# A change to a kernel

A Trainium2 kernel in raw Bass. Each change is traced through the code before it is run; then its result is given, and at the end why.

## The inputs

From the reference program:

~~~python
D_MODEL = 1024
BATCH = 1
SEQ = 512
DEPTH = 1
D_MIX = D_MODEL
ATTN_WIDTH = D_MIX // 2
SSM_WIDTH = D_MIX - ATTN_WIDTH
QK_NOPE_DIM = 128
QK_ROPE_DIM = 64
V_HEAD_DIM = 128
N_ATTN_HEADS = ATTN_WIDTH // V_HEAD_DIM
Q_RANK = D_MODEL // 4
KV_RANK = D_MODEL // 8
ROPE_THETA = 10000.0
Q_BLOCK = 128
SSM_GROUP_CH = 16
SSM_GROUPS = SSM_WIDTH // SSM_GROUP_CH
SSM_STATE = 64
DT_MIN = 1e-3
DT_MAX = 1e-1
EPS = 1e-6
SPLITS = (Q_RANK, KV_RANK, QK_ROPE_DIM, ATTN_WIDTH, SSM_WIDTH, SSM_WIDTH)
D_IN = sum(SPLITS)
DEPTH_2 = 2
HEAD_DIM = 64
N_NSA_HEADS = 8
N_NSA_KV = 2
NSA_GROUP = N_NSA_HEADS // N_NSA_KV
N_FOX_HEADS = 8
MIX_WIDTH = (N_NSA_HEADS + N_FOX_HEADS) * HEAD_DIM
N_BRANCH = 3
CMP_LEN = 32
CMP_STRIDE = 16
CMP_HIDDEN = 256
SEL_BLOCK = 64
SEL_TOPK = 16
WINDOW = 512
SEL_Q_BLOCK = 32
ROPE_THETA_2 = 500000.0
ROPE_DIMS = HEAD_DIM // 4
D_FF = 4 * D_MODEL
NORM_EPS = 1e-6
NEG_INF = -1e30
FORCED_SCORE = 1e4
NSA_Q_COLS = N_NSA_HEADS * HEAD_DIM
def setup_inputs(seed=0):
    out = dict(first_inputs(seed))
    for name, value in second_inputs(seed + 1).items():
        if name != "x":
            out[name + "_2"] = value
    return out
def setup_inputs(seed=0):
    import zlib
    import numpy as np
    out = dict(_drawn_inputs(seed))
    spreads = {}
    factors = {'s5_lam_re': 200.0,
     'b_glu': 8.0,
     'b_nsa_gate_2': 36.326,
     'cmp_pos_k_2': 8.0,
     'cmp_b1_k_2': 64.0,
     'cmp_b2_k_2': 200.0,
     'cmp_b1_v_2': 8.0,
     'cmp_b2_v_2': 6.528,
     's5_lam_im': 24.896,
     's5_log_dt': 26.168,
     's5_b_re': 34.376,
     's5_b_im': 34.432,
     's5_c_re': 34.008,
     's5_c_im': 34.472}
    for name, (base, spread) in spreads.items():
        noise = np.random.default_rng([zlib.crc32(name.encode()), seed]).standard_normal(out[name].shape)
        drawn = base * np.exp(spread * noise) if base else spread * noise
        out[name] = __import__('jax').numpy.asarray(drawn.astype(out[name].dtype))
    for name, factor in factors.items():
        out[name] = (out[name] * factor).astype(out[name].dtype)
    return out
~~~

## The kernel

This version passes the check below. Parts that the changes do not touch are left out, as marked.

~~~python
from contextlib import ExitStack
from collections import namedtuple
import numpy as np
import concourse.bass as bass
from concourse import mybir
F32 = mybir.dt.float32
F32R = mybir.dt.float32r
I32 = mybir.dt.int32
ALU = mybir.AluOpType
ACT = mybir.ActivationFunctionType
AX_X = mybir.AxisListType.X
P = 128
SEQ = 512
D = 1024
# ... lines 15 to 26 left out
HD = 64
# ... lines 28 to 40 left out
NPJ, NPM = 24, 6
FG, NG = 8, NF // 8
J_OUT, J_MLP = NPJ, NPJ + KD
# ... lines 44 to 146 left out
def build(nc, a, out, first=True, second=True):
    names = (
        "x_in0 x_in1 x_in2 x_in3 rows_in consts_in small_in postgain_in wring0 wring1 wring2 wring3 wring4 wring5 wring6 wring7 "
        "cols_ps cols_ready const_set "
        "sq rstd xn xT x_gained x_hi hT w_hi w_lo x_new out_ps post_sq post_y post_rstd "
        "proj proj_sb perm rot rot_cos gate_e gate "
# ... lines 153 to 160 left out
    with ExitStack() as ctx:
        sem = namedtuple("Semaphores", names)(*[ctx.enter_context(nc.semaphore("s_" + n)) for n in names])
# ... lines 163 to 166 left out
        psum = ctx.enter_context(nc.psum_tensor("ps", [P, 8, 512], F32))
        ps = [psum[:, b, :] for b in range(8)]
# ... lines 169 to 173 left out
        ident, swap2 = sb("ident", P), sb("swap2", P)
        tri, cos2, sin2 = sb("tri", SEQ), sb("cos2", SEQ), sb("sin2", SEQ)
# ... lines 176 to 178 left out
        postg = sb("postg", D)
# ... lines 180 to 192 left out
        mn, rs, rg = sb("mn", 4), sb("rs", NU), sb("rg", 3, 8)
        cmn, csum = sb("cmn", NH), sb("csum", NH)
        BIGW = 28672
        at_BIG = nc.sbuf_base
        BIG = sb("BIG", BIGW)
        def parts(name, byte, *free):
            return nc.alloc_sbuf_tensor_at(name, [P, *free], F32R, offset=byte)
        HT_R, WR_R = parts("HT_R", at_HT, KD, SEQ), parts("WR_R", at_WR, NS, 1024)
        def carve(at, *shape):
            n = int(np.prod(shape))
            assert at + n <= BIGW, (at, n)
            v = BIG[:, at:at + n]
            if len(shape) == 2:
                v = v.rearrange("p (a b) -> p a b", b=shape[1])
            if len(shape) == 3:
                v = v.rearrange("p (a b c) -> p a b c", b=shape[1], c=shape[2])
            return v
        qT, qrT = carve(0, 4, SEQ), carve(2048, 4, SEQ)
        ksT, kwT = carve(4096, 2, SEQ), carve(5120, 2, SEQ)
        fq, fk = carve(6144, NH, SEQ), carve(10240, NH, SEQ)
        vn, fv = carve(14336, T, 256), carve(15360, T, 512)
        U_HI = [parts(f"U_HI{i}", at_BIG + 4 * n, 1792) for i, n in enumerate((0, 1792, 24576))]
        U_LO = [parts(f"U_LO{i}", at_BIG + 4 * n, 1792) for i, n in enumerate((4096, 5888, 26368))]
        U_ALL = [BIG[:, n:n + 1792] for n in (4096, 5888, 26368)]
        A21_ = carve(3584, 2, 256)
        uT_hi, uT_lo = parts("uT_hi", at_BIG, FG, SEQ), parts("uT_lo", at_BIG + 4 * 4096, FG, SEQ)
        Y = carve(8192, T, D)
        A0 = 21504
        xn = carve(A0, 2, D)
        junk = carve(A0 + 2048, D)
        relu = [carve(7680, SEQ), nc.alloc_sbuf_tensor_at("relu1", [P, SEQ], F32, offset=at_ff + 4 * 1024)[:]]
        UP_HI = [parts("UP_HI0", at_ff, 1024), parts("UP_HI1", at_postg, 1024)]
        H11, H2 = ([parts(f"{n}{i}", at_BIG + 4 * (at + w * i), w) for i in range(2)] for n, at, w in (("H11", 28160, 256), ("H2", 14336, 512)))
        T_ALL = [carve(12288, 1024), carve(15360, 1024)]
        quarter = lambda t, half: Y[:, 2 * t:2 * t + 2, 512 * half:512 * half + 512]
        Z = [carve(A0, 2, 512), quarter(0, 0), quarter(1, 0), quarter(0, 1), quarter(1, 1), carve(A0 + 1024, 2, 512), carve(A0 + 2048, 2, 512)]
        HL_IN = [carve(17408, KD, SEQ), parts("HL_IN", at_BIG + 4 * 17408, KD, SEQ)]
        HL_MLP = [carve(17408, KD, SEQ), parts("HL_MLP", at_BIG + 4 * 17408, KD, SEQ)]
        WH_FIRST = parts("WH_FIRST", at_BIG + 4 * 6144, 8, 1024)
        WH_LAST = parts("WH_LAST", at_BIG + 4 * (A0 + 3072), 4, 1024)
        WH_MLP = [parts(f"WH_MLP{i}", at_BIG + 4 * n, 1024) for i, n in enumerate((12288, 13312, 15360, 16384))]
        WH_N1 = parts("WH_N1", at_BIG + 4 * (A0 + 4608), 4, 2, 288)
        WH_OUT = parts("WH_OUT", at_BIG, 6, 1024)
        WH_OUT6, WH_OUT7 = parts("WH_OUT6", at_BIG + 4 * 14336, 1024), parts("WH_OUT7", at_BIG + 4 * 6144, 1024)
        HL_MIX = [carve(17408, KD, SEQ), parts("HL_MIX", at_BIG + 4 * 17408, KD, SEQ)]
# ... lines 238 to 243 stand in the diff
        E = [carve(A0 + 5120, LP, 2 * NCMP), carve(A0 + 5120 + LP * 2 * NCMP, LP, 2 * NCMP)]
        PR = [carve(A0 + 3072, 2, SEQ), carve(A0 + 4096, 2, SEQ), carve(A0, 2, SEQ)]
        PT = carve(A0 + 5120, 4, SEQ)
        CS, CP = carve(A0, NH, 32), carve(A0 + 256, KVG, P)
        CX = carve(A0 + 512, KVG, P)
        CO = carve(A0 + 1024, NH // 2, SEQ)
        R_PRE1, R_QN, R_KVN, R_AO, R_SO = 0, 8, 10, 11, 15
        R_NORM, R_B1, R_POS, R_B2K, R_BF = 19, 51, 59, 123, 125
        def t_blocks(w, n):
            return w.rearrange("(k p) c -> p k c", p=P)[:, :, n[0]:n[1]]
        def down_count(l, half, i):
            return 8 * l + 4 * half + i + 1
        def step_done(l, n):
            return 7 * (NSTEP * l + n + 1)
        units = []
        def unit(name, slots, pieces, sema, value):
            units.append(Unit(name, slots, pieces, (sema, value)))
        def colblock(name, w, c, n, sema, value):
            unit(name, 1, [((0, n), t_blocks(w, (c, c + n)))], sema, value)
        def quad(name, pieces, sema, value):
            unit(name, 4, pieces, sema, value)
        if first:
            one_units(a, unit, colblock, quad, t_blocks, sem)
        B1 = int(first)
        if second:
            for l in range(DEPTH):
                w = a["w_in_2"][l]
                at = 0
                pieces = []
                for c, n in ((C_VS, P), (C_VW, P), (C_GATE, NGATE), (C_FF, 8)):
                    pieces.append(((at, n), t_blocks(w, (c, c + n))))
                    at += n
                pj = lambda n: NPJ * l + n + 1
                quad(f"n1_{l}", pieces, sem.proj, pj(3))
                for i, c in enumerate((C_KC, C_VC, C_KS, C_KW)):
                    colblock(f"t{4 + i}_{l}", w, c, P, sem.proj, pj(4 + i))
                for i, kind in enumerate("kv"):
                    w1 = a[f"cmp_w1_{kind}_2"][l]
                    unit(f"w1{kind}_{l}", 4, [(None, w1.rearrange("(k p) c -> p k c", p=P))], sem.hid_ps, 2 * l + i + 1)
                for i in range(4):
                    colblock(f"t{8 + i}_{l}", w, C_Q + P * i, P, sem.proj, pj(8 + i))
                quad(f"n2_{l}", [((0, 512), t_blocks(w, (C_FV, C_FV + 512)))], sem.proj, pj(15))
                for i in range(8):
                    colblock(f"t{16 + i}_{l}", w, C_FQ + P * i, P, sem.proj, pj(16 + i))
                for half in range(2):
                    quad(f"wo{half}_{l}", [((0, 512), t_blocks(a["w_out_2"][l], (512 * half, 512 * half + 512)))], sem.out_ps,
                         8 * (B1 + l) + 6 + 2 * half)
                def up_unit(f):
                    colblock(f"up{f}_{l}", a["w_up_2"][l], P * f, P, sem.up_ps, NF * l + f + 1)
                def step_units(d, sweep):
                    for i in range(2):
# ... lines 295 to 299 left out
                        unit(f"st{n}_{l}", 1, pieces, sem.prod, step_done(l, n))
# ... lines 301 to 310 left out
                for half in range(2):
                    for i in range(4):
                        f = F_PLAIN + 2 * i
                        wd = a["w_down_2"][l][P * f:P * f + 2 * P, 512 * half:512 * half + 512]
                        unit(f"dn{4 * half + i}_{l}", 1, [(None, wd.rearrange("(k p) c -> p k c", p=P))],
# ... lines 316 to 337 left out
        def split_of(j):
# ... lines 339 to 342 left out
            if j < NPJ:
                return f"t{j}", 0, None
            return f"wo{(j - J_OUT) // 4}", (j - J_OUT) % 4, None
        def parts_of(l, j):
            name, i, width = split_of(j)
            u = by_name[f"{name}_{l}"]
            if j < NPJ:
# ... lines 350 to 356 left out
        def split_hi(act, l, j):
            u, hi, lo, whole = parts_of(l, j)
            act.wait_ge(wring[u.slot], u.landed)
            if 8 <= j < 12:
                act.wait_ge(sem.proj, NPJ * l + 4)
            elif 12 <= j < 16:
                act.wait_ge(sem.proj, NPJ * l + j - 7)
            elif 20 <= j < NPJ:
                act.wait_ge(sem.proj, NPJ * l + j - 3)
# ... lines 366 to 370 left out
        def split(pe, l, j):
            pe.wait_ge(sem.w_lo, NSPLIT * l + j + 1)
            _, hi, lo, _ = parts_of(l, j)
            return hi, lo
        def up_parts(l, f):
            u = by_name[f"up{f}_{l}"]
            hi = WH_MLP[f] if f < 4 else UP_HI[f % 2]
            return u, hi[:], WR_R[:, u.slot, :], WR[:, u.slot, :]
        def up_hi(act, l, f):
            u, hi, lo, whole = up_parts(l, f)
            act.wait_ge(wring[u.slot], u.landed)
            if f == 5:
                act.wait_ge(sem.post_y, 8 * (B1 + 2 * l + 1))
# ... lines 384 to 390 left out
        def down_parts(l, i):
            u = by_name[f"dn{i}_{l}"]
# ... lines 393 to 405 left out
        def set_free(queue, l, n):
            if n < 2:
                queue.wait_ge(sem.up_ps, NF * l + 2 * n + 2)
            else:
                queue.wait_ge(sem.prod, step_done(l, n - 2))
        def step_hi(act, l, n):
            u, i = by_name[f"st{n}_{l}"], n % 2
# ... lines 413 to 418 left out
        def step_sums(dve, l, n):
            u, t = by_name[f"st{n}_{l}"], T_ALL[n % 2]
# ... lines 421 to 426 left out
        def step_lo(dve, l, n):
            u, i = by_name[f"st{n}_{l}"], n % 2
# ... lines 429 to 437 left out
        def step_right(l, n, b):
            u, i = by_name[f"st{n}_{l}"], n % 2
# ... lines 440 to 481 left out
        def norm_evacuate_one(engine, queue, t, half):
            i = 2 * t + half
            queue.wait_ge(sem.xT, i + 1)
# ... lines 485 to 506 left out
        def norm_hi(act, v, low, t):
            for i in (2 * t, 2 * t + 1):
                hi, _, whole = norm_parts(low, i)
# ... lines 510 to 543 left out
        def post_gained(dve, w, e):
# ... lines 545 to 548 left out
            nc.vector.tensor_tensor(Y[:, t, 512 * half:512 * half + 512], ps[post_bank(w, t, half)][:],
                                    postg[:, 512 * half:512 * half + 512], ALU.mult).then_inc(sem.post_y, 1)
        def post_add(dve, w, t):
            dve.wait_ge(sem.post_rstd, T * w + t + 1)
            dve.wait_ge(sem.post_y, 8 * w + order_of(w).index((t, 1)) + 1)
# ... lines 554 to 620 left out
        def dve_link(ins, eng=nc.vector):
            chains["dve"] += 1
            ins.then_inc(sem.dve_chain, 1)
            eng.wait_ge(sem.dve_chain, chains["dve"])
# ... lines 625 to 632 left out
        if first:
# ... lines 634 to 636 left out
            ZN = postg[:].rearrange("p (a n) -> p a n", a=2)
# ... lines 638 to 661 left out
            C8, S8 = (v[:].rearrange("p (g n) -> p g n", n=L) for v in (cos2, sin2))
# ... lines 663 to 1523 left out
        PAIRS = [(kind, j) for j in range(NH // 2) for kind in ("sel", "win")] + [("fox", j) for j in range(NH // 2)]
        def score_parts(l):
            return (3 * H1 + 1 if first else 0) + 6 * l
        def group_of(u):
            pair = u // 4
            return pair // 2 if pair < NH else pair - NH // 2
        def last_unit(group):
            return 8 * group + 7 if group < NH // 2 else 4 * (group + NH // 2) + 3
        def q_of(kind, h, t):
            tok = slice(P * t, P * t + P)
            if kind == "fox":
                return fq[0:HD + 2, h, tok]
            o = HD * (h % 2)
            return qrT[o:o + HD, h // 2, tok]
        def k_of(kind, h, n):
            if kind == "fox":
                return fk[0:HD + 2, h, 0:n]
            o = HD * (h % 2)
            return {"sel": ksT, "win": kwT}[kind][o:o + HD, h // 4, 0:n]
        def v_of(kind, h, b):
            if kind == "fox":
                return fv[:, b, HD * h:HD * h + HD]
            o = {"sel": 0, "win": P}[kind] + HD * (h // 4)
            return vn[:, b, o:o + HD]
        t_of = lambda u: T - 1 - u % 4
        def two_pe(pe, l):
            v = 1 + 2 * l
            w0 = B1 + 2 * l
            def bank_free(n):
                if n >= 8:
                    pe.wait_ge(sem.proj_sb, NPJ * l + n - 3)
            def wide_product(bank, j, low, tok=slice(0, SEQ)):
                w = split(pe, l, j)
                for k in range(KD):
                    last = product(bank[:, tok], [v[:, P * k:P * k + P] for v in w],
                                   [v[:, k, tok] for v in (HT_R, low[1])], k == 0, k == KD - 1)
                return last
            def natural(n, t, name, width):
                bank_free(n)
                for k in range(KD):
                    w = split(pe, l, (0 if name == "n1" else 12) + k // 2)
                    if name != "n1":
                        w = [v.rearrange("p (k c) -> p k c", c=512) for v in w]
                    x = [v[:, k, P * t:P * t + P] for v in (HT_R, HL_IN[1])]
                    last = product(proj_bank(n)[:, 0:width], x, [v[:, k % 2, :] for v in w], k == 0, k == KD - 1)
                last.then_inc(sem.proj, 1)
# ... lines 1570 to 1582 stand in the diff
                    pe.wait_ge(sem.cs_o, T * l)
                wv = block_of(f"w1{'kv'[i]}_{l}", pe, CMP_HID)
                for j in range(2):
                    for k in range(LP):
                        last = nc.tensor.matmul(ps[6 + i][:, 64 * j:64 * j + 2 * NCMP], wv[:, k, P * j:P * j + P],
                                                E[i][:, k, :], start=(k == 0), stop=(k == LP - 1))
                last.then_inc(sem.hid_ps, 1)
            def compressed():
                pe.wait_ge(sem.hid, 4 * l + 2)
                for j in range(2):
                    last = nc.tensor.matmul(ps[6][:, 0:2 * NCMP], w2k[:, l, j, :], hidk[:, j, 0:2 * NCMP],
                                            start=(j == 0), stop=(j == 1))
                last.then_inc(sem.kc_ps, 1)
                pe.wait_ge(sem.hid_rep, l + 1)
                for g in range(KVG):
                    for j in range(2):
                        last = nc.tensor.matmul(ps[7][:, HD * g:HD * g + HD], hidr[:, j, g, :, :].rearrange("p r n -> p (r n)"),
                                                w2v[:, l, j, :], start=(j == 0), stop=(j == 1))
                last.then_inc(sem.vc_ps, 1)
            def forget_transpose():
                pe.wait_ge(sem.proj_sb, NPJ * l + 4)
                if l:
                    pe.wait_ge(sem.vc, l)
                for t in range(T):
                    last = nc.tensor.transpose(ps[7][0:8, P * t:P * t + P], gf[:, t, NGATE:NGATE + 8], ident[:])
                last.then_inc(sem.ff_T, 1)
            def cmp_scores(t):
                if t == 0:
                    pe.wait_ge(sem.kc, l + 1)
                    pe.wait_ge(sem.rot, NPM * (l + 1))
                else:
                    pe.wait_ge(sem.cs_p, T * l + t)
                for j in range(4):
                    last = nc.tensor.matmul(ps[4][:, HD * j:HD * j + HD], qT[:, j, P * t:P * t + P],
                                            kcBD[:, j // 2, :, :].rearrange("p o n -> p (o n)"), start=True, stop=True)
                last.then_inc(sem.cs_ps, 1)
            def cmp_transpose(t):
                pe.wait_ge(sem.cs_p, T * l + t + 1)
                if t:
                    pe.wait_ge(sem.cs_pT, T * l + t)
                for g in range(KVG):
                    last = nc.tensor.transpose(ps[5][:, P * g:P * g + P], CP[:, g, :], ident[:])
                last.then_inc(sem.cs_pT_ps, 1)
            def cmp_values(t):
                pe.wait_ge(sem.cs_pT, T * l + t + 1)
                if t == 0:
                    pe.wait_ge(sem.vc, l + 1)
                    pe.wait_ge(sem.kc, l + 1)
                else:
                    pe.wait_ge(sem.cs_o, T * l + t)
                for j in range(NH // 2):
                    h = 2 * (j % 2)
                    last = nc.tensor.matmul(ps[6][:, P * j:P * j + P], vBD[:, j // 2, h:h + 2, :].rearrange("p h d -> p (h d)"),
                                            CX[:, j // 2, :], start=True, stop=True)
                last.then_inc(sem.cs_o_ps, 1)
            for n in range(4):
                pe.wait_ge(sem.hT, 8 * v + 2 * n + 2)
                natural(n, n, "n1", 288)
                if n < 2:
                    norm_transpose(pe, v, n + 2)
            transposed(4)
            transposed(5)
# ... lines 1645 to 1667 stand in the diff
                if t < T:
                    cmp_scores(t)
                if 1 <= t <= T:
                    cmp_transpose(t - 1)
                if 2 <= t <= T + 1:
                    cmp_values(t - 2)
            def scores(u):
                kind, j = PAIRS[u // 4]
                t = t_of(u)
                if u == 0:
                    pe.wait_ge(sem.rot, NPM * (l + 1))
                    pe.wait_ge(sem.proj_sb, NPJ * l + 22)
                elif u == 1:
                    pe.wait_ge(sem.proj_sb, NPJ * (l + 1))
                elif u == 4 * NH:
                    pe.wait_ge(sem.aug_ones, l + 1)
                    pe.wait_ge(sem.ff_rows, 32 * (l + 1))
                if u < 4 * NH:
                    if u % 8 == 0:
                        pe.wait_ge(sem.score_lo, score_parts(l) + 3 + u // 8)
                    m, n, tok = ("sel", "win").index(kind), max(P * (t + 1), 256), slice(P * t, P * t + P)
                    for o in range(2):
                        if u >= 2:
                            pe.wait_ge(sem.s_exp, NU * l + 2 * (u - 2) + o + 1)
                        nc.tensor.matmul(s_bank(u, o)[:, 0:n], Q_HL[2 * j + o][:, tok], K_HI[m][:, j // 2, 0:n], start=True, stop=False)
                    for o in range(2):
                        nc.tensor.matmul(s_bank(u, o)[:, 0:n], Q_HL[2 * j + o][HD:P, tok], K_LO[2 * m + j // 2][HD:P, 0:n],
                                         start=False, stop=True).then_inc(sem.s_ps, 1)
                    return
                for o in range(2):
                    if u >= 2:
                        pe.wait_ge(sem.s_exp, NU * l + 2 * (u - 2) + o + 1)
                    h = 2 * j + o
                    nc.tensor.matmul(s_bank(u, o)[:, 0:P * (t + 1)], q_of(kind, h, t), k_of(kind, h, P * (t + 1)),
                                     start=True, stop=True).then_inc(sem.s_ps, 1)
            def turned_copied(u):
                pe.wait_ge((sem.pT_dve, sem.pT_act)[u % 2], NU2 // 2 * l + u // 2 + 1)
            def probabilities_turn(u):
                if u == 0:
                    pe.wait_ge(sem.cs_o, T * (l + 1))
                if u:
                    turned_copied(u - 1)
                for o in range(2):
                    pe.wait_ge(sem.p_scaled, NU * l + 2 * u + o + 1)
                    for b in range(t_of(u) + 1):
# ... lines 1713 to 1756 left out
            def up(f, tok=slice(0, SEQ)):
                pe.wait_ge(sem.w_lo, NSPLIT * l + up_number(f) + 1)
                _, hi, lo, _ = up_parts(l, f)
# ... lines 1760 to 1823 left out
            def down_right(i, half):
                pe.wait_ge(sem.w_lo, NSPLIT * l + J_DOWN + 4 * half + i // 2 + 1)
                _, hi, lo, _ = down_parts(l, 4 * half + i // 2)
# ... lines 1827 to 1854 left out
        def two_act(act, l, post_gain):
            v = 1 + 2 * l
            w0 = B1 + 2 * l
# ... lines 1858 to 1861 left out
            def evacuate(n):
                act.wait_ge(sem.proj, NPJ * l + n + 1)
# ... lines 1864 to 1872 left out
                elif n < 8:
                    last = copy(kraw[:, n - 6, :], src[:])
                elif n < 12:
                    last = copy(qT[:, n - 8, :], src[:], -SCALE2)
# ... lines 1877 to 1882 left out
                last.then_inc(sem.proj_sb, 1)
            def k_hi(m):
                act.wait_ge(sem.rot, NPM * l + m + 1)
                for g in range(KVG):
                    for o in range(2):
                        last = copy(K_HI[m][HD * o:HD * o + HD, g, :], kraw[HD * g:HD * g + HD, m, :])
                last.then_inc(sem.score_hi, 1)
            def q_hi(j):
                if j == 0:
                    act.wait_ge(sem.rot, NPM * (l + 1))
# ... lines 1893 to 1895 left out
                if j == 3:
                    act.wait_ge(sem.post_y, 8 * w0)
# ... lines 1898 to 1959 left out
            for u in range(NU2 + 4):
# ... lines 1961 to 1978 left out
                if u == 36:
                    act.wait_ge(sem.s_ps, NU * l + 4 * NH * 2)
                    post_gain(w0, a["g_post_mix_2"][l:l + 1, :])
# ... lines 1982 to 1987 left out
            mix_to_norm_act(act, w0, mixed(B1 + l), HL_MLP, lambda i: up_hi(act, l, i))
# ... lines 1989 to 2036 left out
                unit_done(c + 1)
                if d + 1 < NST:
                    pair_hi(2 * d + 2)
                up_hi(act, l, c + 3)
                if d + 1 < NST:
                    pair_hi_sums(2 * d + 2)
            for f in range(F_PLAIN + 2, NF):
                unit_done(f)
                if f + 2 < NF:
                    up_hi(act, l, f + 2)
                else:
                    down_hi(act, l, 2 * (f + 2 - NF))
                    down_hi(act, l, 2 * (f + 2 - NF) + 1)
            post_gain(w0 + 1, a["g_post_mlp_2"][l:l + 1, :])
            for i in range(4, 8):
                down_hi(act, l, i)
            summed = lambda e: (sem.mlp_sum, 8 * l + e + 1)
            q = lambda e: post_square(act, w0 + 1, e, summed)
            if l + 1 == DEPTH:
                for e in range(8):
                    q(e)
                return
            squares = lambda t: norm_square(act, v + 2, t, (sem.x_new, T * (w0 + 1) + t + 1))
            for e in range(4):
                q(e)
            q(4)
            split_hi(act, l + 1, 0)
            split_hi(act, l + 1, 1)
            squares(0)
            q(5)
            split_hi(act, l + 1, 2)
            split_hi(act, l + 1, 3)
            squares(1)
            q(6)
            norm_hi(act, v + 2, HL_IN, 0)
            squares(2)
            q(7)
            norm_hi(act, v + 2, HL_IN, 1)
            squares(3)
            norm_hi(act, v + 2, HL_IN, 2)
            norm_hi(act, v + 2, HL_IN, 3)
        proj_bank = lambda n: ps[n % 4 + (4 if n < 4 else 0)]
        def two_dve(dve, l):
            v = 1 + 2 * l
            w0 = B1 + 2 * l
# ... lines 2082 to 2089 stand in the diff
                else:
                    last = nc.vector.tensor_tensor(qrT[:, m - 2, :], rcos[:, m % 2, :], rsin[:, m % 2, :], ALU.add)
                last.then_inc(sem.rot, 1)
            def k_lo(m):
                dve.wait_ge(sem.score_hi, score_parts(l) + m + 1)
                for g in range(KVG):
                    mine = slice(HD * g, HD * g + HD)
                    last = nc.vector.tensor_tensor(K_LO[2 * m + g][HD:P, :], kraw[mine, m, :], K_HI[m][mine, g, :].bitcast(F32), ALU.subtract)
                last.then_inc(sem.score_lo, 1)
            def q_lo(j):
                even, odd = Q_HL[2 * j], Q_HL[2 * j + 1]
                dve.wait_ge(sem.score_hi, score_parts(l) + 3 + j)
                nc.vector.tensor_tensor(even[0:HD, :], qrT[0:HD, j, :], even[0:HD, :].bitcast(F32), ALU.subtract)
                nc.vector.tensor_tensor(odd[0:HD, :], qrT[HD:P, j, :], odd[HD:P, :].bitcast(F32), ALU.subtract).then_inc(sem.score_lo, 1)
            def hidden_repeated():
                dve.wait_ge(sem.hid, 4 * l + 4)
                for j in range(2):
                    last = nc.vector.tensor_copy(hidr[:, j, :, :, :], hidv[:, j, :, None, :].to_broadcast([P, KVG, 4, 32]))
                last.then_inc(sem.hid_rep, 1)
            def compressed():
                dve.wait_ge(sem.kc_ps, l + 1)
                for o in range(2):
                    r = slice(HD * o, HD * o + HD)
                    last = nc.vector.tensor_scalar(kcBD[r, :, o, 0:NCMP], ps[6][r, 0:2 * NCMP].rearrange("p (g n) -> p g n", g=KVG),
                                                   cols[r, R_B2K + l:R_B2K + l + 1], None, ALU.add)
                last.then_inc(sem.kc, 1)
                dve.wait_ge(sem.vc_ps, l + 1)
                for i in range(4):
                    r = slice(32 * i, 32 * i + 32)
                    last = nc.vector.tensor_tensor(vBD[r, :, i, :], ps[7][r, 0:P].rearrange("p (g d) -> p g d", g=KVG),
                                                   b2v[r, l, None, :].to_broadcast([32, KVG, HD]), ALU.add)
                last.then_inc(sem.vc, 1)
            def cmp_softmax(t):
                dve.wait_ge(sem.cs_ps, T * l + t + 1)
                if t:
                    dve.wait_ge(sem.cs_pT_ps, T * l + t)
                dve_link(nc.vector.tensor_tensor(CS, ps[4][:, 0:256].rearrange("p (h n) -> p h n", n=32),
                                                 cmask[:, t, None, :].to_broadcast([P, NH, 32]), ALU.add))
                dve_link(nc.vector.tensor_reduce(cmn[:], CS, AX_X, ALU.min))
                nc.vector.tensor_tensor(CS, cmn[:, :, None].to_broadcast([P, NH, 32]), CS, ALU.subtract)\
                    .then_inc(sem.cs_exp, 1)
                dve.wait_ge(sem.cs_exp, 2 * (T * l + t) + 2)
                pv = CP.rearrange("p g (h n) -> p (g h) n", n=32)
                dve_link(nc.vector.tensor_reduce(csum[:], pv, AX_X, ALU.add))
                dve_link(nc.vector.reciprocal(csum[:], csum[:]))
# ... lines 2135 to 2145 left out
            dve.wait_ge(sem.proj_sb, NPJ * l + 4)
# ... lines 2147 to 2230 left out
            mix_to_norm_dve(dve, w0, HL_MLP, lambda i: up_lo(dve, l, i))
# ... lines 2232 to 2273 left out
            dve_link(plus(2, 6))
            up_lo(dve, l, F_PLAIN + 6)
            dve_link(plus(4, 6))
            up_lo(dve, l, F_PLAIN + 7)
            for i in range(8):
                down_lo(dve, l, i)
                if i == 5:
                    add_outputs(dve, l, 0, range(T))
            w = w0 + 1
            for e in range(4):
                post_gained(dve, w, e)
            if l + 1 == DEPTH:
                for t in range(T):
                    add_outputs(dve, l, 1, [t])
                    post_gained(dve, w, 4 + t)
                    post_add(dve, w, t)
                return
            add_outputs(dve, l, 1, [0])
            post_gained(dve, w, 4)
            split_lo(dve, l + 1, 0)
            split_lo(dve, l + 1, 1)
            post_add(dve, w, 0)
            add_outputs(dve, l, 1, [1])
            norm_scale(dve, v + 2, 0)
            post_gained(dve, w, 5)
            post_add(dve, w, 1)
            split_lo(dve, l + 1, 2)
            split_lo(dve, l + 1, 3)
            add_outputs(dve, l, 1, [2])
            norm_scale(dve, v + 2, 1)
            norm_evacuate(dve, v + 2, 0, HL_IN)
            post_gained(dve, w, 6)
            post_add(dve, w, 2)
            add_outputs(dve, l, 1, [3])
            norm_evacuate(dve, v + 2, 1, HL_IN)
            norm_scale(dve, v + 2, 2)
            post_gained(dve, w, 7)
            post_add(dve, w, 3)
            norm_evacuate(dve, v + 2, 2, HL_IN)
            norm_scale(dve, v + 2, 3)
            norm_evacuate(dve, v + 2, 3, HL_IN)
        def add_outputs(dve, l, half, tiles):
            for t in tiles:
                dve.wait_ge(sem.down, down_count(l, half, t if half else 3))
                bank, y = ps[in_bank(t, half)][:], Y[:, t, 512 * half:512 * half + 512]
                nc.vector.tensor_tensor(bank, bank, y, ALU.add).then_inc(sem.mlp_sum, 1)
# ... lines 2320 to 2325 stand in the diff
                for g in range(KVG):
                    src = window(X2[i], g)
                    last = nc.gpsimd.tensor_tensor(E[i][:, :, NCMP * g:NCMP * g + NCMP], src,
                                                   cols[:, r0:r0 + LP, None].to_broadcast([P, LP, NCMP]), ALU.add)
                last.then_inc(sem.cmp_E, 1)
            for m in range(NPM):
                pool.wait_ge(sem.proj_sb, NPJ * l + 7 + m)
                if m >= 2:
                    pool.wait_ge(sem.rot, NPM * l + m - 1)
                src = kraw[:, m, :] if m < 2 else qT[:, m - 2, :]
                nc.gpsimd.tensor_tensor(rcos[:, m % 2, :], src, cos2[:], ALU.mult).then_inc(sem.rot_cos, 1)
            pool.wait_ge(sem.proj, NPJ * l + 16)
            pool.wait_ge(sem.rot_cos, NPM * (l + 1))
            nc.gpsimd.memset(fq[HD:HD + 2, :, :], 1.0)
            nc.gpsimd.memset(fk[HD:HD + 2, :, :], 1.0).then_inc(sem.aug_ones, 1)
            pool.wait_ge(sem.aug_ones, l + 1)
            def scale_unit(u):
                kind, j = PAIRS[u // 4]
                t = t_of(u)
                pool.wait_ge(sem.p_factor, NU2 * l + u + 1)
                w = P * (t + 1)
                for o in range(2):
                    i = 3 * (2 * j + o) + (1 if kind == "sel" else 2)
                    g = ones[:, 0:1] if kind == "fox" else gate[:, t, i:i + 1]
                    nc.gpsimd.tensor_scalar(PR[u % 3][:, o, 0:w], PR[u % 3][:, o, 0:w], rg[:, u % 3, o:o + 1], g, ALU.mult, ALU.mult)\
                        .then_inc(sem.p_scaled, 1)
            def mix_lo(k):
                pool.wait_ge(sem.mixT_hi, KD * l + k + 1)
                nc.gpsimd.tensor_tensor(HL_MIX[1][:, k, :], HL_MIX[0][:, k, :], HT_R[:, k, :].bitcast(F32), ALU.subtract)\
                    .then_inc(sem.mixT_lo, 1)
            for u in range(NU2):
                scale_unit(u)
                if u in MIX_LO:
                    mix_lo(MIX_LO.index(u))
            for k in range(len(MIX_LO), KD):
                mix_lo(k)
            mix_to_norm_pool(pool, w0, HL_MLP)
            for p in range(NPAIR):
                part = lambda i: U_ALL[p % 3][:, 256 * i:256 * i + 256]
                pool.wait_ge(sem.u_act, N_ACT * l + 5 * p + 3)
                pool_link(nc.gpsimd.tensor_tensor(part(S1), A21_[:, p % 2, :], part(A22), ALU.add))
                pool_link(nc.gpsimd.tensor_tensor(part(S2), part(S1), part(A11), ALU.subtract))
                nc.gpsimd.tensor_tensor(part(S3), part(A11), A21_[:, p % 2, :], ALU.subtract)
                nc.gpsimd.tensor_tensor(part(S4), part(A12), part(S2), ALU.subtract).then_inc(sem.u_pool, 1)
                pool.wait_ge(sem.u_pool, N_POOL * l + 3 * p + 1)
                for n, cols_ in enumerate((slice(0, 768), slice(768, 1792))):
# ... lines 2372 to 2381 left out
            if l + 1 == DEPTH:
                for t in range(T):
                    post_factor(pool, w0 + 1, t)
                return
            post_factor(pool, w0 + 1, 0)
            norm_rstd(pool, v + 2, 0)
            post_factor(pool, w0 + 1, 1)
            norm_rstd(pool, v + 2, 1)
            post_factor(pool, w0 + 1, 2)
            norm_lo(pool, v + 2, HL_IN, 0)
            norm_rstd(pool, v + 2, 2)
            post_factor(pool, w0 + 1, 3)
# ... lines 2394 to 2399 left out
            ap = [list(d) for d in v.ap]
            return bass.AP(v.tensor, v.offset, [ap[0], [2, LP], [CMP_STRIDE, NCMP]])
        OUT_SPLITS = [38, 39, 41, 42, 44, 45, 47]
        MIX_HI = [14, 22, 30, 37, 43, 46, 50]
        MIX_LO = [16, 24, 32, 39, 45]
        s_bank = lambda u, o: ps[2 * (u % 2) + o]
        o_bank = lambda group: ps[6 + group % 2]
        vectors1, vectors2 = [], []
        if first:
            vectors1 += [(R_PRE1, a["pre_norm_g"][0]), (R_QN, a["q_norm_g"][0]), (R_KVN, a["kv_norm_g"][0]),
                        (R_AO, a["attn_out_g"][0]), (R_SO, a["ssm_out_g"][0])]
        for l in range(DEPTH):
            vectors2 += [(R_NORM + 16 * l, a["g_pre_mix_2"][l]), (R_NORM + 16 * l + 8, a["g_pre_mlp_2"][l]),
                        (R_B1 + 2 * l, a["cmp_b1_k_2"][l]), (R_B1 + 4 + 2 * l, a["cmp_b1_v_2"][l]),
                        (R_POS + LP * l, a["cmp_pos_k_2"][l].rearrange("(k o) d -> (k o d)", o=2)),
                        (R_POS + 32 + LP * l, a["cmp_pos_v_2"][l].rearrange("(k o) d -> (k o d)", o=2))]
        late = [(cos2[:], a["c_cos2"]), (sin2[:], a["c_sin2"])]
        small = [(swap2[:], a["c_swap2"]), (tri[:], a["c_tri"]),
                 (cmask[:], a["c_cmask"].rearrange("p (t n) -> p t n", t=T)), (valid[:], a["c_valid"])]
        for l in range(DEPTH):
            small += [(gbias[:, l, :], a["b_nsa_gate_2"][l:l + 1, :].to_broadcast([P, NGATE])),
                      (b2v[:, l, :], a["cmp_b2_v_2"][l:l + 1, :].to_broadcast([P, HD])),
                      (w2k[:, l, :, 0:HD], a["cmp_w2_k_2"][l].rearrange("(j p) d -> p j d", p=P)),
                      (w2k[:, l, :, HD:P], a["cmp_w2_k_2"][l].rearrange("(j p) d -> p j d", p=P)),
                      (w2v[:, l, :, :], a["cmp_w2_v_2"][l].rearrange("(j p) d -> p j d", p=P))]
        N_ROWS1, N_EARLY = 16 * len(vectors1), 16 * len(small) + 16
        N_SMALL = N_EARLY + 16 * len(late)
        N_ROWS = N_ROWS1 + 16 * (len(vectors2) + 3)
        def turn_rows(pe):
            pe.wait_ge(sem.rows_in, N_ROWS)
            nc.tensor.transpose(ps[5][:, 0:ROWS], rows[:], ident[:]).then_inc(sem.cols_ps, 1)
        def copy_cols(dve):
            dve.wait_ge(sem.cols_ps, B1 + 1)
            nc.vector.tensor_copy(cols[:, R_NORM:ROWS], ps[5][:, R_NORM:ROWS]).then_inc(sem.cols_ready, 1)
            dve.wait_ge(sem.cols_ready, B1 + 1)
        def load_rows(queue, rows_, vectors):
            for r, src in vectors:
                k = src.shape[0] // P
                queue.dma_start(rows_[r:r + k, :], src.rearrange("(k p) -> k p", p=P)).then_inc(sem.rows_in, 16)
        def load_small(queue):
            queue.wait_ge(sem.rows_in, N_ROWS1)
            queue.wait_ge(sem.const_set, 6)
            load_rows(queue, rows, vectors2)
            for o in range(2):
                queue.dma_start(rows[R_B2K:R_B2K + DEPTH, HD * o:HD * o + HD], a["cmp_b2_k_2"][0:DEPTH, :]).then_inc(sem.rows_in, 16)
# ... lines 2445 to 2450 stand in the diff
            for t in range(T):
                sp.dma_start(X[:, t, :], a["x"][P * t:P * t + P, :]).then_inc(x_in[t], 16)
            if first:
                one_params_dma(sp)
            for u in units:
                if u.name == "za":
                    one_bc_dma(sp, 0)
                    load_small(sp)
                    sp.dma_start(POS, a["positions"].to_broadcast([P, SEQ])).then_inc(sem.small_in, 16)
                    one_bc_dma(sp, 1)
                if u.name == "ga":
                    one_bc_dma(sp, 2)
                if u.name == "uq":
                    one_bc_dma(sp, 3)
                if u.name == "glu":
                    sp.wait_ge(sem.small_in, N_EARLY)
                    sp.wait_ge(sem.turned, 4 * NQ)
                    for dst, src in late:
                        sp.dma_start(dst, src).then_inc(sem.small_in, 16)
                for s, n in u.free:
                    sp.wait_ge(s, n)
                for where, src in u.pieces:
                    dst = slots(u)
                    if where is not None:
                        width = 512 if u.slots == 4 else P
                    if where is not None and where[0] == "q":
                        _, c, h, n = where
                        dst = dst[:, c:c + h * n].rearrange("p (h n) -> p h n", h=h)
                    elif where is not None and where[0] == "s":
                        dst = dst[:, where[1]:where[1] + 512].rearrange("p (h c) -> p h c", h=2)
                    elif where is not None:
                        dst = dst.rearrange("p (k c) -> p k c", c=width)[:, 0:src.shape[1], where[0]:where[0] + where[1]]
                    elif len(src.shape) == 3:
                        dst = dst.rearrange("p (k c) -> p k c", c=src.shape[2])[:, 0:src.shape[1], :]
# ... lines 2485 to 2490 stand in the diff
            nc.gpsimd.memset(neghalf[:], -0.5).then_inc(sem.const_set, 1)
            nc.gpsimd.memset(rows[:], 0.0).then_inc(sem.const_set, 1)
            nc.gpsimd.memset(ones[:], 1.0).then_inc(sem.const_set, 1)
            nc.gpsimd.memset(kcBD[:], 0.0).then_inc(sem.const_set, 1)
            nc.gpsimd.memset(vBD[:], 0.0).then_inc(sem.const_set, 1)
            nc.gpsimd.memset(hidv[:], 0.0).then_inc(sem.const_set, 1)
            pool.wait_ge(sem.const_set, 6)
            if first:
                one_pool(pool)
            if second:
                pool.wait_ge(sem.cols_ready, B1 + 1)
                pool.wait_ge(sem.small_in, N_SMALL)
                for l in range(DEPTH):
                    two_pool(pool, l)
        @block.scalar
        def _(act):
            act.dma_start(ident[:], a["c_ident"]).then_inc(sem.consts_in, 16)
            def post_gain(w, src):
                if w:
                    act.wait_ge(sem.post_y, 8 * w)
                act.dma_start(postg[:], src.to_broadcast([P, D])).then_inc(sem.postgain_in, 16)
            if first:
                load_rows(act, rows1, vectors1)
                one_act(act, post_gain)
            if second:
                act.wait_ge(sem.cols_ready, B1 + 1)
                act.wait_ge(sem.small_in, N_SMALL)
                for l in range(DEPTH):
                    two_act(act, l, post_gain)
            n = (B1 + 2 * DEPTH if second else 1)
            for t in range(T):
                act.wait_ge(sem.x_new, T * (n - 1) + t + 1)
                act.dma_start(out[P * t:P * t + P, :], X[:, t, :]).then_inc(sem.out_done, 16)
        @block.tensor
        def _(pe):
            pe.wait_ge(sem.consts_in, 16)
            pe.wait_ge(sem.const_set, 6)
            if first:
                pe.wait_ge(sem.rows_in, N_ROWS1)
                nc.tensor.transpose(ps[7][:, 0:R_NORM], rows1[:], ident[0:R_NORM, 0:R_NORM]).then_inc(sem.cols_ps, 1)
            else:
                turn_rows(pe)
            if first:
                one_pe(pe)
            if second:
# ... lines 2536 to 2539 left out
        def _(dve):
            dve.wait_ge(sem.const_set, 6)
# ... lines 2542 to 2576 left out
~~~

## The check

Each version is built for the chip and then run in the instruction-level simulator with its race detector on. The run must end, and the outputs must be finite and agree with the reference within bounds. A version can fail by a data race, a semaphore race, a deadlock, NaN or inf, wrong values, a read of memory that it has not written, or a refusal by the build. The simulator fills memory that was never written with NaN and refuses most reads of bytes that still belong to an earlier tile.

## Change 1, to the kernel above

~~~diff
--- before.py
+++ after.py
@@ -238,6 +238,7 @@
         K_HI = [parts(f"K_HI{i}", at_BIG + 4 * (4096 + 1024 * i), 2, SEQ) for i in range(2)]
         K_LO = [parts(f"K_LO{i}", at, SEQ) for i, at in enumerate((at_ff, at_ff + 2048, at_ff + 4096, at_hidr))]
         Q_HL = [parts(f"Q_HL{i}", at, SEQ) for i, at in enumerate([at_BIG + 2048 * n for n in (0, 1, 2, 3, 4, 5, 6)] + [at_postg])]
+        PERM = postg[:].rearrange("p (i n) -> p i n", i=2)
         junk2 = carve(A0 + 4096, 512)
         kraw, rcos, rsin = carve(A0, 2, SEQ), carve(A0 + 1024, 2, SEQ), carve(A0 + 2048, 2, SEQ)
         X2 = [carve(A0 + 3072, 2, SEQ), carve(A0 + 4096, 2, SEQ)]
@@ -1570,13 +1571,6 @@
             def transposed(n):
                 bank_free(n)
                 wide_product(proj_bank(n), n, HL_IN).then_inc(sem.proj, 1)
-            def permute(m):
-                n = 6 + m
-                pe.wait_ge(sem.proj_sb, NPJ * l + n + 1)
-                if m >= 2:
-                    pe.wait_ge(sem.rot, NPM * l + m - 1)
-                src = kraw[:, m, :] if m < 2 else qT[:, m - 2, :]
-                nc.tensor.matmul(ps[4 + m % 2][:], swap2[:], src, start=True, stop=True).then_inc(sem.perm, 1)
             def hidden(i):
                 pe.wait_ge(sem.cmp_E, 2 * l + i + 1)
                 if l:
@@ -1645,23 +1639,16 @@
             forget_transpose()
             transposed(6)
             transposed(7)
-            permute(0)
             hidden(0)
             pe.wait_ge(sem.ff_z, l + 1)
             hidden(1)
-            permute(1)
             transposed(8)
             transposed(9)
-            permute(2)
             compressed()
             transposed(10)
-            permute(3)
             transposed(11)
-            permute(4)
             for n in range(12, 16):
                 natural(n, n - 12, "n2", 512)
-                if n == 12:
-                    permute(5)
             for n in range(16, 24):
                 transposed(n)
                 t = n - 16
@@ -2082,8 +2069,8 @@
             for j in range(4, 8):
                 split_lo(dve, l, j)
             def rotate(m):
-                dve.wait_ge(sem.perm, NPM * l + m + 1)
-                dve_link(nc.vector.tensor_tensor(rsin[:, m % 2, :], ps[4 + m % 2][:], sin2[:], ALU.mult))
+                dve.wait_ge(sem.perm, 64 * (NPM * l + m + 1))
+                dve_link(nc.vector.tensor_tensor(rsin[:, m % 2, :], PERM[:, m % 2, :], sin2[:], ALU.mult))
                 dve.wait_ge(sem.rot_cos, NPM * l + m + 1)
                 if m < 2:
                     last = nc.vector.tensor_tensor(kraw[:, m, :], rcos[:, m % 2, :], rsin[:, m % 2, :], ALU.add)
@@ -2320,6 +2307,8 @@
         def two_pool(pool, l):
             v = 1 + 2 * l
             w0 = B1 + 2 * l
+            pool.wait_ge(sem.post_y, 8 * w0)
+            nc.gpsimd.memset(postg[:], 0.0).then_inc(sem.const_set, 1)
             for i in range(2):
                 pool.wait_ge(sem.proj_sb, NPJ * l + 5 + i)
                 r0 = R_POS + 32 * i + LP * l
@@ -2445,6 +2434,17 @@
             queue.dma_start(rows[R_BF:R_BF + DEPTH, 0:8], a["b_forget_2"][0:DEPTH, :]).then_inc(sem.rows_in, 16)
             for dst, src in small:
                 queue.dma_start(dst, src).then_inc(sem.small_in, 16)
+        def swap_rows(queue, l, m):
+            queue.wait_ge(sem.proj_sb, NPJ * l + 7 + m)
+            if m < 2:
+                queue.wait_ge(sem.const_set, 7 + l)
+            if NPM * l + m:
+                queue.wait_ge(sem.rot, NPM * l + m)
+            src = kraw[:, m, :] if m < 2 else qT[:, m - 2, :]
+            for r in (0, HD):
+                for i in (0, 8):
+                    queue.dma_start(PERM[r + i:r + i + 8, m % 2, :], src[r + 8 - i:r + 16 - i, :]).then_inc(sem.perm, 16)
+        SWAP_AT = {"w1k": (0,), "w1v": (1,), "t16": (2,), "t17": (3,), "t18": (4,), "t19": (5,)}
         block = ctx.enter_context(nc.Block())
         @block.sync
         def _(sp):
@@ -2485,6 +2485,9 @@
                     else:
                         dst = dst[:, 0:src.shape[1]]
                     sp.dma_start(dst, src).then_inc(wring[u.slot], 16)
+                name, _, l = u.name.partition("_")
+                for m in SWAP_AT.get(name, ()):
+                    swap_rows(sp, int(l), m)
             sp.wait_ge(sem.out_done, 16 * T)
         @block.gpsimd
         def _(pool):
~~~

### Trace

1. Hunks in order.
- 238: `PERM`, an F32 view of `postg` as [128, 2, 512]; bytes shared with `Q_HL[7]` (`at_postg`) and `UP_HI[1]`.
- 1570: `permute` removed: matmul into `ps[4 + m % 2]`, increment of `perm`.
- 1645: its six calls removed from the PE stream.
- 2082: `rotate` waits for `perm` at 64·(NPM·l+m+1) and reads `PERM[:, m % 2, :]`.
- 2320: the Pool waits for `post_y`, clears `postg`, and increments `const_set`.
- 2445: `swap_rows`, four DMAs of [8, 512] each adding 16 to `perm`; table `SWAP_AT`.
- 2485: SP calls `swap_rows` after issuing certain weight units.

2. Is the partition map a complete exchange? `PERM[r + i:r + i + 8, ...]` takes `src[r + 8 - i:r + 16 - i, :]`. For r=0, i=0, rows 0–7 receive 8–15; for i=8, rows 8–15 receive 0–7. For r=64 the same happens in 64–79. `ROPE_DIMS = HEAD_DIM // 4` is 16, so the half-exchange covers the rotated rows. The contents of `c_swap2` and `c_sin2` are left out, so the location of the sign cannot be read. No printed line shows a sign in the permutation.

3. Are the remaining rows of `PERM` defined? `rotate` reads all 128 rows, while the DMAs fill 32. `nc.gpsimd.memset(postg[:], 0.0)` clears both halves, all 1024 columns. Its increment takes `const_set` from 6 to 7 for l=0 and to 8 for l=1, matching `7 + l`. SP waits for it at m=0 and m=1, hence before the first DMA into either half. DVE sees the DMAs and, through them, the clear. Later m overwrite the same 32 rows. Finite rows and no uninitialised read follow.

4. Could the clear strike a live `postg`? For l=0 with the first part, `w0 = B1 + 2 * l` is 1, and the Pool waits for `post_y` 8: all eight `post_gained` reads of w=0. For l=1, w0=3 and the value is 24, the reads of w=2. `UP_HI[1]` is older: the gain load for w0+1, whose data those reads consume, follows the up units on ACT (`unit_done(f)`). The Pool reaches this wait having already issued its last `post_factor` of the previous layer, so DVE is not left needing Pool work behind it. The extra `const_set` increment comes from the same in-order Pool stream after six, so it cannot satisfy a wait for 6 early.

5. The later tenant of those bytes is `Q_HL[7]`. ACT's `q_hi(j)` at j=0 waits `sem.rot, NPM * (l + 1)`, after all six rotations. The last reads of `PERM` precede that. `post_gain(w0, ...)` at u=36 also follows `s_ps` of the score units. These overlaps are ordered.

6. Semaphore arithmetic, with NPM=6. For l=0: m=0 raises `perm` to 64, m=1 to 128, m=5 to 384; for l=1, m=5 gives 768. Can increments of m+1 help fill the wait for m? `swap_rows` for m waits `rot` at NPM·l+m, which counts rotate(m−1), itself after `perm` 64·(NPM·l+m). So only four DMAs of one m are outstanding, and 64 needs every one complete. The Trainium skill's DMA page says HWDGE fills in the shares of unused engines, so an eight-row transfer still adds exactly 16 and only the full count shows the data landed. All four belong to one wait, so mixed partial completions do not release it.

7. Source and destination hazards. `queue.wait_ge(sem.proj_sb, NPJ * l + 7 + m)` is n=6+m evacuated: 7 for `kraw[:,0]`, 9 for `qT[:,0]`, 12 for `qT[:,3]`. In-place `kraw` addition in rotate follows both the `perm` wait and the `rot_cos` wait, so SP's and the Pool's reads finish first. `PERM[:, m%2]` is rewritten only after rotate(m−1), later than rotate(m−2). The new DVE multiplication has two SBUF inputs starting at partition 0 and one SBUF output: legal, with no quadrant mismatch.

8. The removed PE instructions carried waits for `proj_sb` 7..12 and `rot`. Does a bank lose its guard? `forget_transpose` waits for `proj_sb` 4, so banks 4–7 are evacuated from n=0..3. `cmp_scores(0)` writes `ps[4]` after `rot` NPM·(l+1); `cmp_transpose` writes `ps[5]` later. `transposed(8)` has `bank_free` at n−3=5, and n=16 waits for 13. `hidden(1)` retains `ff_z`. The PE no longer reads `kraw`, so no source guard is missed there.

9. Does SP stall before something needed for its own wait? Units before the first call: n1, t4–t7, w1k. Swap 0 needs proj_sb 7; t6 is already issued. Could ACT sit in `split_hi` of t8 before evacuating 6? If the eight ring buffers go round in unit order, t8 reuses w1k's space, whose release is `hid_ps` from `hidden(0)`. In the passing PE order `permute(0)`, waiting for proj_sb 7, preceded `hidden(0)`; evacuation 6 therefore had to come before t8 could land. Slot assignment is left out, but this is consistent.

10. Swap 1 follows w1v and needs proj_sb 8 and rot 1. rotate(0) needs swap 0 and `rot_cos` 1; the Pool's earlier `cmp_E` needs proj_sb 5 and 6 only. t8 must wait for this. If ACT split t8 before evacuating 7, or DVE ran split_lo(8) before rotate(0), a cycle would form. Lines 1898–1959 and 2147–2230 are left out; no printed line shows that order.

11. Middle and last trips: swap 2 follows t16, waiting proj_sb 9 and rot 2; t8–t11 and n2 are all issued before it, so projections 8–15 have their weights. Swap 5 follows t19, needs proj_sb 12 and rot 5, and blocks t20. `split_hi` for j=20 waits proj 17, well after t16–t19 are issued. rotate(2) would need to precede DVE's split of t17, rotate(3) that of t18. The placement after all weights for n=8..15 leaves this natural; the exact ACT and DVE orders are left out.

12. Name parsing: `"w1k_0".partition("_")` gives `w1k` and `0`; `int` runs only on matching names. DMA shapes are [8, 512] both sides, F32 both sides, no cast, suitable for SP.

13. Weighing: data and count checks close. The riskiest new access is the DMA into `PERM`, closed by the `const_set` wait, `queue.wait_ge(sem.rot, NPM * l + m)` and DVE's full-count `perm` wait. The remaining possibility is a hang from SP blocking the weight stream (steps 10–11), resting on unprinted orders; behind it, a sign held in `c_swap2`. The printed lines favour a pass.

Verdict before the run: it passes the check (chance of passing: 66 in 100).

### Result

The version passed the check.

## Why change 1 passed

A near version failed with a semaphore race:

~~~text
SemaphoreRace: SP (I-269) increments semaphore 135:s_perm from 64 to 80 and is not ordered after DVE (I-15838)'s wait for it >= 64, which can be met by SP (I-258) (incremented it to 16), SP (I-259) (incremented it to 32), SP (I-260) (incremented it to 48), SP (I-261) (incremented it to 64) and also by SP (I-259) (incremented it to 32), SP (I-260) (incremented it to 48), SP (I-261) (incremented it to 64) and this update: on hardware the wait may pass after either.
~~~

From that version to this one:

~~~diff
--- before.py
+++ after.py
@@ -2439,6 +2439,6 @@
             if m < 2:
                 queue.wait_ge(sem.const_set, 7 + l)
-            else:
-                queue.wait_ge(sem.rot, NPM * l + m - 1)
+            if NPM * l + m:
+                queue.wait_ge(sem.rot, NPM * l + m)
             src = kraw[:, m, :] if m < 2 else qT[:, m - 2, :]
             for r in (0, HD):
~~~

The change could most easily have broken where four SP DMAs per `m` all count into `perm`, and `rotate` on DVE waits for 64 per `m`. In `swap_rows`, `if NPM * l + m:` with `queue.wait_ge(sem.rot, NPM * l + m)` keeps it right. The `rot` count NPM·l+m includes rotate(m−1), which increments `rot` only after its own wait `dve.wait_ge(sem.perm, 64 * (NPM * l + m + 1))` has passed. Thus at most one group of four is in flight, and each wait can be met only by its own four DMAs.

The near version waited on `rot` only for `m >= 2`, and there for one rotation fewer. Nothing held m=1 behind rotate(0). The message says this: SP I-269 takes `s_perm` from 64 to 80 unordered with DVE I-15838's wait for 64, which I-258 to I-261 should meet, but which I-259 to I-261 plus I-269 could also meet. I-269 is likely the first DMA of m=1.

The rule comes from the message, and the Trainium skill's DMA page agrees: with two DMAs in flight on one semaphore, an early completion of the later fills the count before the earlier has landed. On a chip, `rotate` could then have read stale rows; not run.

The trace in hindsight. The forecast was right. Step 6 decided it: it asked whether increments of m+1 could help fill the wait for m, and closed that with the `rot` wait. Its 64, 128, 384 and 768 recount correctly.

Step 11 is false in "rotate(2) would need to precede DVE's split of t17, rotate(3) that of t18". Swap 2, which holds back t17, waits for `rot` 2, so rotate(1) is the one needed; t18 stands behind swap 3 and needs rotate(2).

Steps 9 to 11 rested on left-out slot assignment and ACT and DVE orders. The pass settles, for the simulator, that SP's waits form no cycle, and that step 2's doubt over a sign in `c_swap2` does no harm to the checked values.

To carry over. When one matmul's increment is replaced by several DMAs counted on a shared semaphore, check that the next group is issued only after an event that follows the consumer's wait for the previous group, or after the full count of the previous group. A wait one consumer step too early can leave two groups in flight.
